# A change to a kernel

A Trainium2 kernel in raw Bass. Each change is traced through the code before it is run; then its result is given, and at the end why.

## The inputs

From the reference program:

~~~python
D_MODEL = 1024
BATCH = 1
SEQ = 512
DEPTH = 1
N_META = 16
D_MIX = D_MODEL
GLA_HEADS = 4
GLA_DK = D_MIX // 4 // GLA_HEADS
GLA_DV = D_MIX // 2 // GLA_HEADS
GLA_RANK = 16
GLA_TAU = 16.0
GLA_CHUNK = 64
GLA_PAD = GLA_CHUNK - N_META
SWA_HEADS = 8
SWA_KV_HEADS = 2
SWA_GROUP = SWA_HEADS // SWA_KV_HEADS
SWA_HD = D_MIX // 2 // SWA_HEADS
SWA_WINDOW = 128
SWA_BLOCK = 128
ROPE_DIM = SWA_HD // 4
ROPE_THETA = 500000.0
D_FF = 4 * D_MODEL
EPS = 1e-5
IN_SIZES = (GLA_HEADS * GLA_DK,
            GLA_HEADS * GLA_DK,
            GLA_HEADS * GLA_DV,
            GLA_HEADS * GLA_DV,
            GLA_RANK,
            SWA_HEADS * SWA_HD,
            SWA_KV_HEADS * SWA_HD,
            SWA_KV_HEADS * SWA_HD)
D_IN = sum(IN_SIZES)
MIX_WIDTH = D_MODEL
M_HEADS = 4
M_HEAD_DIM = (MIX_WIDTH // 2) // M_HEADS
M_WIDTH = M_HEADS * M_HEAD_DIM
CONV_WIDTH = 4
CHUNK = 64
D_HEADS = 4
D_HEAD_DIM = (MIX_WIDTH // 2) // (2 * D_HEADS)
D_WIDTH = D_HEADS * 2 * D_HEAD_DIM
def setup_inputs(seed=0):
    out = dict(first_inputs(seed))
    for name, value in second_inputs(seed + 1).items():
        if name != "x":
            out[name + "_2"] = value
    return out
def setup_inputs(seed=0):
    import zlib
    import numpy as np
    out = dict(_drawn_inputs(seed))
    spreads = {}
    factors = {'norm_mix_w': 3.104,
     'b_gate': 2.841,
     'gla_norm_w': 6.266,
     'sinks': 64.0,
     'norm_ff_w': 3.295,
     'final_norm_w': 2.853,
     'ada_b_2': 3.47,
     'norm1_g_2': 8.0,
     'conv_b_2': 48.141,
     'mlstm_norm_g_2': 8.0,
     'lambda_q1_2': 3.534,
     'lambda_k1_2': 3.298,
     'lambda_q2_2': 4.383,
     'lambda_k2_2': 3.769,
     'diff_norm_g_2': 8.0,
     'norm2_g_2': 8.0,
     'peer_w_query_2': 3.416,
     'peer_sub_keys_2': 3.419,
     'peer_u_2': 3.818,
     'peer_v_2': 3.409,
     'final_g_2': 8.394}
    for name, (base, spread) in spreads.items():
        noise = np.random.default_rng([zlib.crc32(name.encode()), seed]).standard_normal(out[name].shape)
        drawn = base * np.exp(spread * noise) if base else spread * noise
        out[name] = __import__('jax').numpy.asarray(drawn.astype(out[name].dtype))
    for name, factor in factors.items():
        out[name] = (out[name] * factor).astype(out[name].dtype)
    return out
~~~

## The kernel

This version passes the check below. Parts that the changes do not touch are left out, as marked.

~~~python
from contextlib import ExitStack
import numpy as np
import concourse.bass as bass
from concourse import mybir
F32 = mybir.dt.float32
U32 = mybir.dt.uint32
R32 = mybir.dt.float32r
BF16 = mybir.dt.bfloat16
ALU = mybir.AluOpType
ACT = mybir.ActivationFunctionType
AX = mybir.AxisListType.X
NT = 4
# ... lines 13 to 17 left out
COLS = [("ident", 128), ("mhalf", 4), ("mixw", 8), ("ffw", 8), ("n1g", 8), ("bgate", 2), ("adab", 48), ("ccol", 8),
        ("convw", 32), ("convb", 8), ("gbi", 1), ("gbf", 1), ("wgu", 256), ("cos", TA), ("sin", TA),
        ("rot", 128), ("masks", 8 * 128), ("wmask", 272), ("negm", 128), ("caus", 128), ("reset", TA),
        ("iota", 128), ("pidx", 1), ("sel", 512)]
COFF = {}
# ... lines 23 to 39 left out
NP_RING = 2
CW = 256
NU = 3
# ... lines 43 to 56 stand in the diff
class Marks(dict):
    counted = False
    def __missing__(self, key):
# ... lines 60 to 65 left out
class Lane:
    def __init__(self, e, own, sems, at):
        self.e, self.own, self.sems, self.at = e, own, sems, at
        self.n, self.passed, self.last = {}, {}, (None, 0)
    def mark(self, name=None, *key, by=1):
        name = name or self.own
        self.n[name] = self.n.get(name, 0) + by
        self.last = (self.sems[name], self.n[name])
        if name != self.own:
            self.at[(name, *key)] = self.last
        return self.sems[name], by
    def wait_ge(self, sem, value):
        if sem is not None and self.passed.get(sem.name, 0) < value:
            self.passed[sem.name] = value
            self.e.wait_ge(sem, value)
# ... lines 81 to 83 left out
STEPS = (
    "mm", "turn", "meta_t", "gl_mm", "gl_tr", "gl_st", "gl_o", "gl_ot", "sw_s", "sw_t", "sw_o", "adam", "ml_c",
    "ml_m", "ml_k", "ml_o", "df_s", "df_t", "df_o", "ot", "tk_s", "id_t", "w_t", "vm", "ada", "lo", "ms", "rows", "q",
    "qb", "lo_x", "meta_v", "ev_v", "gl_q", "gl_cp", "gl_dl", "gl_kh",
    "gl_S", "gl_og", "gl_ms", "gl_on", "sw_b", "sw_m", "sw_p", "mx_lo", "res", "adas", "ff_s", "ff_lo", "cv_0",
    "cv_y", "mg", "ml_b", "lam", "hn_s", "ml_d", "ml_w", "ml_h", "df_m", "df_p", "df_h", "o_lo", "tk_e", "tk_g",
# ... lines 90 to 93 left out
    "gw_t", "gw_c", "wn",
)
def build(nc, packs, rows, brows, x, meta, W, skT, ucols, utab, vtab, out):
    ctx = ExitStack()
    with ctx:
# ... lines 99 to 104 left out
        raw = sb("raw", NP_RING * 8 * CW)
# ... lines 106 to 109 left out
        sm = sb("small", 640)
# ... lines 111 to 143 left out
        A2b = cols[:, COFF["masks"][0]:COFF["masks"][0] + 1024]
# ... lines 145 to 182 left out
        Qd, Kd = (co(1024).rearrange("p (a c) -> p a c", a=2) for _ in range(2))
# ... lines 184 to 205 left out
        csil = sm[:, 96:104]
        acc = [col("reset", 0, 256), col("reset", 256, 512)]
        ones = col("rot")
        sc1 = sm[:, 104:112]
# ... lines 210 to 231 left out
        Pd = [co2(512) for _ in range(4)]
        aTt = [co2(512).rearrange("p (j c) -> p j c", j=4) for _ in range(2)]
        ho4, sqb = co2(2048).rearrange("p (t c) -> p t c", t=NT), co2(2048)
        ac, emc = sm[:, 128:144], sm[:, 144:160]
        dn = sm[:, 160:164]
        sel = cols[0:4, COFF["sel"][0]:COFF["sel"][0] + 512]
        dg8 = sm[:, 300:428]
        lt, ls = sm[:, 208:272], sm[:, 272:276]
        sc_m2.close()
        sc_c = scope()
# ... lines 242 to 247 stand in the diff
        c3 = Carve(big2, 12288, BIG2)
        skw = c3(2048)
# ... lines 250 to 261 stand in the diff
        wT = c3(256).rearrange("p (i k) -> p i k", i=2)
        gwT = c3(256).rearrange("p (i k) -> p i k", i=2)
        i1T = c3(256)
        i2b = c3(128).bitcast(BF16).rearrange("p (i k) -> p i k", i=2)
        actT0 = c3(256)
        gw = dead("sel", 512).rearrange("p (t k) -> p t k", t=NT)
        eid = dead("wgu", 256).bitcast(U32).rearrange("p (i k) -> p i k", i=2)
        eidf = dead("rot", 128)
# ... lines 270 to 278 stand in the diff
        actT1 = sb("actT1", 256)
        Adt = Aj[:, :].rearrange("p (t j) -> p j t", j=JC)
        Atd = Aj[:, :].rearrange("p (t j) -> p t j", j=JC)
        un = [raw[:, i * 1024:(i + 1) * 1024].rearrange("p (k c) -> p k c", k=8) for i in range(NU)]
        hb = hres[:, 0:1024]
        qslot = lambda t: [big2[:, 4096 + t * 2048 + i * 1024:5120 + t * 2048 + i * 1024] for i in range(2)]
# ... lines 285 to 292 stand in the diff
        NG = len(gs)
        slot_at, times, follows = [], [], []
        free, count = [], [0] * NG
# ... lines 296 to 303 left out
        sems = {n: ctx.enter_context(nc.semaphore(n))
                for n in (*OWN, *LANDED, *STEPS, *(f"l_g{i}" for i in range(NG)))}
        at = Marks()
# ... lines 307 to 316 left out
        def raw_of(n):
            name, i = order[n]
            return raw[:, (n % NP_RING) * 2048:(n % NP_RING) * 2048 + W[name][i].shape[1]]
# ... lines 320 to 323 left out
        def beside(*gens):
            gens = list(gens)
            while gens:
                for g in list(gens):
                    if next(g, "end") == "end":
# ... lines 329 to 333 left out
        def both(*gens):
            gens = list(gens)
            while gens:
                for g in list(gens):
                    if next(g, "end") == "end":
# ... lines 339 to 341 left out
        def ada_upto(name, i):
            u = unit[name, i] + 1
            return sum(o[0] == "ada" for o in order[:next(n for n, o in enumerate(order) if unit.get(o) == u)])
        def gathered(st, t, k):
            n = STAGES.index((st, t)) * NB + k
            return slot_at[n], (sems[f"l_g{slot_at[n]}"], 16 * times[n])
        def gather_before(st, t, k):
            n = follows[STAGES.index((st, t)) * NB + k]
# ... lines 350 to 352 left out
            return ("dot", pt, n % NB) if ps == "U" else ("vm", pt, n % NB)
        def pace(st, t, i):
            for what, a, z, first, last in BESIDE[st, t]:
# ... lines 356 to 364 stand in the diff
            return sems[f"l_pan{n % NP_RING}"], 16 * (n // NP_RING + 1)
        def both_of(f, g):
            def h(t):
# ... lines 368 to 370 left out
        def tensor_program(e):
# ... lines 372 to 465 left out
            def rope(i):
                xap, _, _, key = ropes[i]
# ... lines 468 to 620 left out
            for q in range(4):
# ... lines 622 to 627 left out
                for i in range(4):
                    pv = panel("ff2", 4 * q + i)
                    end = (q, i) == (3, 3)
                    for t in range(NT):
                        o = ring(("ff2", q, i, t), "ev_v", fb[:5] if end else fb)
                        c = slice(t * 128, (t + 1) * 128)
# ... lines 634 to 725 left out
            for k in range(8):
                o3, b, h4 = (hoM if k < 4 else hoD), k % 4, k % 4
                if k > 3:
                    P.wait_ge(*at["o_lo", k - 4])
                for t in range(NT):
                    ins = e.transpose(PS[b][:, t * 128:(t + 1) * 128], o3[:, t, h4 * 128:(h4 + 1) * 128], ident)
# ... lines 732 to 756 left out
                P.wait_ge(*at[held[b]])
            def turn(what, t, src, free):
                P.wait_ge(*at[held[4]])
# ... lines 760 to 766 stand in the diff
                    turn("gw_t", t, gw[:, t, :], ("gw_c", t))
            def dense(j):
                pair, c = j // 2, 256 * (j % 2)
# ... lines 770 to 787 left out
                                   rhs=Atd[:, 4 * g + q, :], start=True, stop=True)
                ins.then_inc(*P.mark("ex", r, g))
            def ext(s):
# ... lines 791 to 797 stand in the diff
                        c = (4 * g + q) % 128
                        ins = e.matmul(PS[6][:, q * 128:(q + 1) * 128], lhsT=identb[:, c:c + 1].to_broadcast([128, 128]),
                                       rhs=i2b[:, i, :], start=True, stop=True)
# ... lines 801 to 803 left out
            def beside_gathers(st, t, i):
                for what, a, z in pace(st, t, i):
                    if what == "topk":
                        a, z = scored(a), scored(z)
                    for n in range(a, z):
                        if what == "topk":
                            keys(*ranked(n))
                        elif what == "ids":
                            ids(RANKED[n])
                        elif what == "dense":
# ... lines 814 to 820 stand in the diff
                        beside_gathers(st, t, k)
                    P.wait_ge(*at["wgt", t])
                    turn("w_t", t, w_[:, t, :], ("w_c", t))
                    continue
                for m in range(32):
                    P.wait_ge(*at["wn", t, m // 2])
# ... lines 827 to 838 left out
        def vector_program(e):
# ... lines 840 to 876 left out
            def mean(st, eps):
                def f(t):
                    V.wait_ge(*at["ssq", st, t])
                    e.tensor_scalar(sm[:, t:t + 1], sm[:, t:t + 1], 1.0 / 1024.0, eps, ALU.mult, ALU.add
                                    ).then_inc(*V.mark("ms", st, t))
                return f
            def scaled(st, rows3):
                def f(t):
                    V.wait_ge(*at["rstd", st, t])
                    e.tensor_scalar(rows3[:, t, :], h3[:, t, :], sm[:, 8 + t:9 + t], None, ALU.mult
                                    ).then_inc(*V.mark("rows", st, t))
                return f
            def turned(st, scale, bias, q2):
                def f(t):
                    for g in range(2):
                        p = PS[6 + g][:, :].rearrange("p (k c) -> p k c", k=4)
                        q = q2[:, g * 512:(g + 1) * 512].rearrange("p (k c) -> p k c", k=4)
                        s_ = scale[:, 4 * g:4 * g + 4].rearrange("p (k o) -> p k o", o=1).to_broadcast([128, 4, 128])
# ... lines 895 to 899 left out
                        if bias is not None:
                            b_ = bias[:, 4 * g:4 * g + 4].rearrange("p (k o) -> p k o", o=1).to_broadcast([128, 4, 128])
# ... lines 902 to 920 left out
            e.tensor_scalar(sm[0:NM, 4:5], sm[0:NM, 4:5], 1.0 / 1024.0, 1e-5, ALU.mult, ALU.add).then_inc(*V.mark("meta_v", "m"))
            V.wait_ge(*at["meta_r", 2])
            e.tensor_scalar(mrow, mrow, sm[0:NM, 12:13], None, ALU.mult).then_inc(*V.mark("meta_v", "s"))
            mw = col("mixw").rearrange("p (k o) -> p k o", o=1).to_broadcast([128, 8, NM])
# ... lines 925 to 990 left out
            def gla():
# ... lines 992 to 1053 left out
                for c in range(NT):
# ... lines 1055 to 1063 left out
                    e.tensor_reduce(s4, sq.rearrange("p (h v) -> p h v", h=4), AX, ALU.add).then_inc(*V.mark())
# ... lines 1065 to 1073 left out
            def swa(g):
# ... lines 1075 to 1077 left out
                for n in range(NT):
# ... lines 1079 to 1089 left out
                    e.tensor_reduce(mx, Sa[:, :, w0:272], AX, ALU.max).then_inc(*V.mark())
# ... lines 1091 to 1261 left out
            def head_norm(i, o3, dst, gate, eps, s4, r4):
# ... lines 1263 to 1265 left out
                e.tensor_reduce(s4, sqb.rearrange("p (n c) -> p n c", c=128), AX, ALU.add).then_inc(*V.mark())
# ... lines 1267 to 1271 left out
                ov = o3.rearrange("p t (h c) -> p (t h) c", h=4)
                V.wait_ge(*at["hn_r", i, 3])
                e.tensor_tensor(ov, ov, r4.rearrange("p (n o) -> p n o", o=1).to_broadcast([128, 16, 128]), ALU.mult
# ... lines 1275 to 1277 left out
            def mlstm():
                for h in range(4):
# ... lines 1280 to 1296 left out
                    for pr in range(2):
# ... lines 1298 to 1311 left out
                        e.tensor_tensor(hoM[:, 2 * pr:2 * pr + 2, h * 128:(h + 1) * 128], p2[:, :, 0:128],
                                        d2.rearrange("p (t o) -> p t o", o=1).to_broadcast([128, 2, 128]), ALU.mult
                                        ).then_inc(*V.mark("ml_h", h, pr))
                        yield
                yield from head_norm("m", hoM, hoM, mo.rearrange("p t (h c) -> p (t h) c", h=4), 1e-6, sm[:, 176:192],
                                     sm[:, 192:208])
            def diff(i2):
                so = sm[:, 276 + 12 * i2:288 + 12 * i2]
                P0, P1 = Pd[2 * i2], Pd[2 * i2 + 1]
                b0, b1 = 3 + 2 * i2, 4 + 2 * i2
                for t in range(NT):
                    n = (t + 1) * 128
                    for h in (i2, i2 + 2):
# ... lines 1325 to 1328 left out
                        for p, b in ((0, b0), (1, b1)):
                            e.tensor_reduce(so[:, p:p + 1], PS[b][:, 0:n], AX, ALU.max).then_inc(*V.mark())
# ... lines 1331 to 1348 left out
            beside(head_norm("d", ho4, hoD, dg8.rearrange("p (o c) -> p o c", o=1).to_broadcast([128, 16, 128]), 1e-6,
                             sm[:, 428:444], sm[:, 444:460]))
# ... lines 1351 to 1357 left out
            def modulated(t):
                V.wait_ge(*at["rstd", "N", t])
                e.scalar_tensor_tensor(out=h2[:, t, :], in0=h3[:, t, :], scalar=sm[:, 8 + t:9 + t], in1=A2b, op0=ALU.mult,
# ... lines 1361 to 1365 left out
            def top16(vals, src, idx, done=None):
                e.max(vals[:, 0:8], src).then_inc(*V.mark())
                V.wait_ge(*V.last)
                e.max_index(idx[:, 0:8], vals[:, 0:8], src).then_inc(*V.mark())
                V.wait_ge(*V.last)
                e.match_replace(src, vals[:, 0:8], src, -3.0e38).then_inc(*V.mark())
                V.wait_ge(*V.last)
# ... lines 1373 to 1425 stand in the diff
                e.tensor_copy(sm[:, 128:136], fv[:, :, 0]).then_inc(*V.mark())
                V.wait_ge(*V.last)
                e.tensor_tensor(gv_, fv, sm[:, 128:136].rearrange("p (h o) -> p h o", o=1).to_broadcast([128, 8, 16]), ALU.subtract
                                ).then_inc(*V.mark("tk_g", t, 0))
                V.wait_ge(*at["tk_x", t])
                e.tensor_reduce(sm[:, 136:144], gv_, AX, ALU.add).then_inc(*V.mark())
                V.wait_ge(*V.last)
                e.reciprocal(sm[:, 136:144], sm[:, 136:144]).then_inc(*V.mark())
                V.wait_ge(*V.last)
                e.tensor_tensor(gv_, gv_, sm[:, 136:144].rearrange("p (h o) -> p h o", o=1).to_broadcast([128, 8, 16]), ALU.mult
                                ).then_inc(*V.mark("tk_g", t, 1))
# ... lines 1437 to 1440 left out
            first_head(7)
            def take_ids(t):
                V.wait_ge(*at["id_t", t])
# ... lines 1444 to 1452 stand in the diff
                    return
                pr = g // 2 - 1
                iot = iotaf[:, r * JC:(r + 1) * JC].rearrange("p (o j) -> p o j", o=1).to_broadcast([128, 8, JC])
                own = i1T[:, 8 * pr:8 * pr + 8].rearrange("p (c o) -> p c o", o=1).to_broadcast([128, 8, JC])
                V.wait_ge(*V.last)
                e.tensor_tensor(jm.rearrange("p (c j) -> p c j", j=JC), iot, own, ALU.is_equal).then_inc(*V.mark())
                V.wait_ge(*V.last)
                V.wait_ge(*at["ex", r, 2 * pr + 1])
                e.tensor_tensor(jm, jm, PS[(5, 7)[pr % 2]][:, :], ALU.mult).then_inc(*V.mark("ex_p", (r, pr)))
                V.wait_ge(*V.last)
                e.tensor_reduce((actT0, actT1)[r][:, 8 * pr:8 * pr + 8], jm.rearrange("p (c j) -> p c j", j=JC), AX, ALU.add
                                ).then_inc(*V.mark())
                if r and pr % 16 == 15:
                    i = pr // 16
                    c = slice(128 * i, 128 * (i + 1))
# ... lines 1468 to 1471 left out
                    V.wait_ge(*at["wn", i, 15])
                    e.tensor_tensor(wT[:, i, :], actT0[:, c], gwT[:, i, :], ALU.mult).then_inc(*V.mark("w_c", 2 + i))
            def finish(t):
                V.wait_ge(*at["vm", t, 127])
                V.wait_ge(*V.last)
                for hf in range(2):
                    ins = e.tensor_tensor(jk2[:, hf * 512:(hf + 1) * 512], PS[hf][:, :], g2b[:, hf * 512:(hf + 1) * 512], ALU.mult)
# ... lines 1479 to 1482 left out
                e.tensor_tensor(hb, hb, jk2, ALU.add).then_inc(*V.mark())
                V.wait_ge(*V.last)
                e.tensor_tensor_reduce(out=jk2, in0=hb, in1=hb, scale=1.0, scalar=0.0, op0=ALU.mult, op1=ALU.add,
                                       accum_out=sm[:, 0:1]).then_inc(*V.mark())
                V.wait_ge(*V.last)
                e.tensor_scalar(sm[:, 0:1], sm[:, 0:1], 1.0 / 1024.0, 1e-6, ALU.mult, ALU.add).then_inc(*V.mark("fin_m", t))
            def finish_out(t):
# ... lines 1490 to 1496 stand in the diff
                        if what == "topk":
                            next(rankings)
                        elif what == "ids":
# ... lines 1500 to 1506 stand in the diff
                        if t and k == 0:
                            finish(0)
                        if t and k == 40:
                            finish_out(0)
                        i, landed = gathered(st, t, k)
                        V.wait_ge(*landed)
# ... lines 1513 to 1518 stand in the diff
                    e.tensor_tensor(w_[:, t, :], w_[:, t, :], gw[:, t, :], ALU.mult).then_inc(*V.mark("wgt", t))
                    V.wait_ge(*at["w_t", t])
# ... lines 1521 to 1530 left out
        def scalar_program(e):
# ... lines 1532 to 1537 left out
            def rounded(u):
                o = next(o for o in unit if unit[o] == u)
                n = slot_of[o]
                hi, _ = halves_of(o)
# ... lines 1542 to 1545 left out
                e.activation(hi, raw_of(n), ACT.Copy).then_inc(*A.mark("hi", u))
# ... lines 1547 to 1549 left out
            def sums(st, junk, after):
                def f(t):
                    A.wait_ge(*after(t))
                    A.wait_ge(*A.last)
                    e.activation(junk, h3[:, t, :], ACT.Square, accum_out=sm[:, t:t + 1]).then_inc(*A.mark("ssq", st, t))
                return f
            def halves(st, s, q2, after):
                def f(t):
                    for g in range(2):
                        p = (PS[6 + g][:, :] if q2 is None else q2[:, g * 512:(g + 1) * 512]).rearrange("p (k c) -> p k c", k=4)
                        A.wait_ge(*at[after, st, t, g])
                        if st == "N" and t >= 2:
                            e.activation(h2T[g][:, :, (t - 2) * 128:(t - 1) * 128], p, ACT.Copy).then_inc(*A.mark())
                        e.activation(s.xh3[:, 4 * g:4 * g + 4, t * 128:(t + 1) * 128], p, ACT.Copy).then_inc(*A.mark("hi_x", st, t, g))
# ... lines 1564 to 1567 left out
            e.activation(sa.xh[:, 8 * TA:NX], zpad, ACT.Copy).then_inc(*A.mark())
            e.activation(sa.xl[:, 8 * TA:NX], zpad, ACT.Copy).then_inc(*A.mark())
            stA = [sums("A", junkA, lambda t: (sems[f"l_x{t}"], 16)), None, None, halves("A", sa, qA, "q")]
            for t in range(NT + 3):
                step(stA, t)
                if t == 0:
                    e.dma_start(cols[:, cut0:NCOL], packs[:, cut0:NCOL]).then_inc(sems["l_pack1"], 16)
                    e.dma_start(rowb[:, :], rows.to_broadcast([128, NROW])).then_inc(sems["l_rows"], 16)
# ... lines 1576 to 1579 left out
            e.activation(junkA[0:NM, :], mrow, ACT.Square, accum_out=sm[0:NM, 4:5]).then_inc(*A.mark("meta", 1))
            A.wait_ge(*at["meta_v", "q"])
            e.activation(sa.xh3[:, :, TX:TA], qm, ACT.Copy).then_inc(*A.mark("meta", "h"))
            fence(0)
            A.wait_ge(sems["l_pack1"], 16)
            def evict(key, dst, z, c0, c1_, fn=ACT.Copy):
                A.wait_ge(*at[("mm", *key)])
                e.activation(dst, PS[bank_of[key]][0:z, c0:c1_], fn).then_inc(*A.mark("ev_a", *key))
            def evict_rows(key, dst, c, n=CW, take=0, fn=ACT.Copy):
# ... lines 1589 to 1612 left out
            def gla():
# ... lines 1614 to 1635 left out
                e.activation(sm[:, 16:24], bc[:, :, 127], ACT.Exp, scale=1.0 / 16.0).then_inc(*A.mark("gl_el", 2))
# ... lines 1637 to 1654 left out
            def swa(g):
                Sa, PT, B, p0 = Sg[g], PTg[g], (4 + 2 * g, 5 + 2 * g), 64 * g
                mx, ng, Z, es_ = (sm[:, 64 + 16 * g + 4 * i:68 + 16 * g + 4 * i] for i in range(4))
                for n in range(NT):
# ... lines 1659 to 1667 left out
                    for bi, c0, w in [(0, 0, 128)] * (n > 0) + [(1, 128, 128), (2, 256, NM)]:
# ... lines 1669 to 1672 left out
                        e.activation(PT[bi][0:w, 0:512], PS[b][0:w, :], ACT.Copy).then_inc(*A.mark("sw_c", g, n, bi))
# ... lines 1674 to 1676 left out
                    e.activation(mixT[p0:p0 + 64, 4:8, n * 128:(n + 1) * 128], PS[b][p0:p0 + 64, :].rearrange("p (j c) -> p j c", j=4),
                                 ACT.Copy).then_inc(*A.mark("sw_x", g, n))
# ... lines 1679 to 1682 left out
            for k in range(8):
                e.activation(sb_.xh3[:, k, 0:TX], mixT[:, k, :], ACT.Copy).then_inc(*A.mark("mx_hi", k))
# ... lines 1685 to 1695 left out
            for i, dst in enumerate((g1b, B2b[:, :], A2b, g2b[:, :], n2row)):
                e.dma_start(dst, brows[:, i * 1024:(i + 1) * 1024].to_broadcast([128, 1024])).then_inc(sems["l_bro"], 16)
            stH = [sums("H1", jkH, lambda t: at["ev_v", "ff2", 3, 3, t]), sums("H", jkH, lambda t: at["rows", "H1", t]), None, None,
                   halves("H", sb_, qH, "qb")]
            for q in range(4):
                for i in range(4):
                    panel("ff1", 4 * q + i)
                    for j in range(2):
# ... lines 1704 to 1713 left out
                        e.activation(AH[:, f, :], w2, ACT.Copy).then_inc(*A.mark("ff_hi", q, f))
# ... lines 1715 to 1722 left out
            for i in range(4):
                panel("w2", i)
                for j in range(2):
# ... lines 1726 to 1729 left out
                    e.activation(ub[:, ch % 2, 3:515], PS[bank_of[key]][:, :], ACT.Copy).then_inc(*A.mark("cv_u", *key))
# ... lines 1731 to 1734 left out
            for i, name, dst, fn in ((10, "dv", dv, ACT.Copy), (12, "mo", mo, ACT.Sigmoid)):
# ... lines 1736 to 1749 left out
            def head_norm(i, o3):
                A.wait_ge(*at["hn_in", i])
                e.activation(sqb, o3.rearrange("p t c -> p (t c)"), ACT.Square).then_inc(*A.mark("hn_a", i))
# ... lines 1753 to 1766 left out
            def diff(i2):
                so = sm[:, 276 + 12 * i2:288 + 12 * i2]
                b0, b1 = 3 + 2 * i2, 4 + 2 * i2
                prev = None
                for t in range(NT):
                    n = (t + 1) * 128
                    for h in (i2, i2 + 2):
# ... lines 1774 to 1785 left out
                        e.activation(aTt[i2].rearrange("p j c -> p (j c)")[:, 0:n], PS[b0][:, 0:n], ACT.Copy
# ... lines 1787 to 1794 left out
            for k in range(8):
                A.wait_ge(*at["ot", k])
                e.activation(sc_.xh3[:, k, 0:TX], PS[k % 4][:, :], ACT.Copy).then_inc(*A.mark("o_hi", k))
# ... lines 1798 to 1800 left out
            order_of_keys = [(0, h) for h in range(8)] + [ranked(n) for n in range(24)]
            def keys(t, h):
                n = order_of_keys.index((t, h))
                A.wait_ge(*at["tk_s", t, h])
                if n > 1:
                    A.wait_ge(*at[("tk_f", *order_of_keys[n - 2])])
                e.activation(sS[h % 2], PS[4][:, 0:256], ACT.Copy).then_inc(*A.mark("tk_c", t, h))
            def weights(t):
# ... lines 1809 to 1814 stand in the diff
                    evict(("wq", 2 * i + a, 0), qT[:, :, 2 * i + a, :], 128, 0, TX)
# ... lines 1816 to 1822 stand in the diff
                    if pair == JC // 2:
                        A.wait_ge(*at["ex", 0, 63])
                    A.wait_ge(*at["dn", j])
                    jl = 2 * pair % JC
                    e.activation(Adt[:, jl:jl + 2, :], PS[2 + pair % 2][:, :].rearrange("p (j t) -> p j t", j=2), ACT.Copy
                                 ).then_inc(*A.mark("dv", pair))
            def ext(s):
                r, g = divmod(s, 65)
# ... lines 1831 to 1838 left out
                elif r:
                    pass
                if r and g in (33, 64):
                    i = 0 if g == 33 else 1
                    c = slice(128 * i, 128 * (i + 1))
                    A.wait_ge(*at["dot", 2 + i, 127])
                    e.activation(actT0[:, c], actT0[:, c], ACT.Gelu).then_inc(*A.mark("gelu", 2 + i))
            def take_gates(t):
                if t >= 2:
                    A.wait_ge(*at["gw_t", t])
                    e.activation(gwT[:, t - 2, :], PS[4][:, 0:128], ACT.Copy).then_inc(*A.mark("gw_c", t))
            def beside_gathers(st, t, i):
                for what, a, z in pace(st, t, i):
                    if what == "topk":
                        for n in range(scored(a), scored(z)):
# ... lines 1854 to 1861 stand in the diff
                            dense(n)
                        else:
                            ext(n)
            def windows(t, s):
# ... lines 1866 to 1868 left out
                    A.wait_ge(*at[("vm", t, 8 * s - 9) if s > 1 else ("vm", t - 1, 119 + 8 * s)])
                e.activation(dst, wT[:, t % 2, :].rearrange("p (j m) -> p j m", j=4)[:, :, 2 * s:2 * s + 2], ACT.Copy
                             ).then_inc(*A.mark("wn", t, s))
# ... lines 1872 to 1877 stand in the diff
                    continue
                for m in range(32):
                    if m == 0:
# ... lines 1881 to 1884 left out
        def gpsimd_program(e):
            G = Lane(e, "pool", sems, at)
            def fence(k):
                at["fence", k, "pool"] = G.last
                G.wait_ge(*G.last)
                for x in ("vec", "act", "pe"):
                    G.wait_ge(*at["fence", k, x])
            def power(dst, src, p, n):
                return e.tensor_tensor(dst, src, mh[0:p, 0:n], ALU.pow)
            def rstd(st):
                def f(t):
                    G.wait_ge(*at["ms", st, t])
                    power(sm[:, 8 + t:9 + t], sm[:, t:t + 1], 128, 1).then_inc(*G.mark("rstd", st, t))
                return f
            G.wait_ge(sems["l_pack0"], 16)
            for t in range(NT + 3):
                step([None, rstd("A"), None, None], t)
            G.wait_ge(*at["meta_v", "m"])
            power(sm[0:NM, 12:13], sm[0:NM, 4:5], NM, 1).then_inc(*G.mark("meta_r", 2))
            fence(0)
            fence(1)
            def gla():
# ... lines 1907 to 1910 left out
                def decay(i):
                    s = LEVELS[i]
                    b3 = bxf.rearrange("p (n s) -> p n s", s=2 * s)
                    if i:
                        G.wait_ge(*at["gl_ex", i - 1])
                    e.tensor_tensor(Df.rearrange("p (n s) -> p n s", s=2 * s), b3,
                                    b3[:, :, s - 1:s].to_broadcast([128, 512 // s, 2 * s]), ALU.subtract).then_inc(*G.mark("gl_d", i))
                e.memset(Am, 0.0).then_inc(*G.mark())
                e.memset(St, 0.0).then_inc(*G.mark("gl_z", 0))
                decay(0)
                for li in range(nl + 1):
                    if li < nl:
                        k_in = Ks if (li + 1) % 2 else Kd
                        G.wait_ge(*at["gl_ex", li])
                        if li > 0:
                            G.wait_ge(*at["gl_mm", li - 1, NT - 1])
                        e.tensor_tensor(k_in, gkT, Efv, ALU.mult).then_inc(*G.mark("gl_k", li + 1))
# ... lines 1928 to 1932 left out
                ss4, r4 = sm[:, 32:48], sm[:, 48:64]
                for c in range(NT):
                    G.wait_ge(*at["gl_ms", c])
                    power(r4[:, 4 * c:4 * c + 4], ss4[:, 4 * c:4 * c + 4], 128, 4).then_inc(*G.mark("gl_r", c))
# ... lines 1937 to 1947 left out
            def head_norm(i, s4, r4):
                for k in range(4):
                    G.wait_ge(*at["hn_s", i, k])
                    power(r4[:, 4 * k:4 * k + 4], s4[:, 4 * k:4 * k + 4], 128, 4).then_inc(*G.mark("hn_r", i, k))
            head_norm("m", sm[:, 176:192], sm[:, 192:208])
            fence(6)
            head_norm("d", sm[:, 428:444], sm[:, 444:460])
# ... lines 1955 to 1958 left out
            e.memset(win, 0.0).then_inc(*G.mark())
# ... lines 1960 to 1965 left out
            def gather(st, t, k, idx):
                i, _ = gathered(st, t, k)
                before = gather_before(st, t, k)
                for m in (fresh[i] if before is None else (at[before],)):
                    G.wait_ge(*m)
                e.indirect_dma_start(gs[i], None, utab if st == "U" else vtab, bass.IndirectOffsetOnAxis(ap=idx, axis=0)
                                     ).then_inc(sems[f"l_g{i}"], 16)
            def rstd_out(t):
                G.wait_ge(*at["fin_m", t])
                power(sm[:, 8:9], sm[:, 0:1], 128, 1).then_inc(*G.mark("fin_r", t))
            for st, t in STAGES:
                for k in range(NB):
# ... lines 1978 to 1984 stand in the diff
                        G.wait_ge(*at["id_c", t])
                        gather(st, t, k, eidT[:, t, 32 * j + m:32 * j + m + 1])
            rstd_out(NT - 1)
        def sync_program(e):
# ... lines 1989 to 2012 left out
            for j in range(NJ):
                if j >= NU:
                    D.wait_ge(*at["dn", j - NU])
                e.dma_start(raw[:, (j % NU) * 1024:(j % NU + 1) * 1024], ucols[:, j * 1024:(j + 1) * 1024]
# ... lines 2017 to 2025 left out
        at.counted = True
        block = ctx.enter_context(nc.Block())
        @block.sync
        def _(e):
            sync_program(e)
        @block.scalar
        def _(e):
            scalar_program(e)
        @block.gpsimd
        def _(e):
            gpsimd_program(e)
        @block.vector
        def _(e):
            vector_program(e)
        @block.tensor
        def _(e):
            tensor_program(e)
def shape_constants():
# ... lines 2044 to 2074 left out
    c["iota"] = np.tile(np.arange(128, dtype=np.float32), (128, 1))
# ... lines 2076 to 2093 left out
    A = np.asarray
# ... lines 2095 to 2124 left out
    P = {
        "w1": [pad(glr)] + cut(gq) + cut(gk) + cut(sqp) + [np.concatenate([sk_, sv_], 1)] + cut(gv_) + cut(gr_),
        "wo1": cut(wop),
        "ff1": cut(ff1),
        "ff2": [ff2[q * 1024:(q + 1) * 1024, h * CW:(h + 1) * CW] for q in range(4) for h in range(4)],
        "ada": cut(ada),
# ... lines 2131 to 2152 left out
~~~

## The check

Each version is built for the chip and then run in the instruction-level simulator with its race detector on. The run must end, and the outputs must be finite and agree with the reference within bounds. A version can fail by a data race, a semaphore race, a deadlock, NaN or inf, wrong values, a read of memory that it has not written, or a refusal by the build. The simulator fills memory that was never written with NaN and refuses most reads of bytes that still belong to an earlier tile.

## Change 1, to the kernel above

~~~diff
--- before.py
+++ after.py
@@ -43,14 +43,14 @@
 JC = 64
 NJ = 128
 NB = 128
-RANKED = (2, 3, 1)
+RANKED = (0, 2, 3, 1)
 BESIDE = {
-    ("U", 0): [("topk", 0, 18, 4, 124), ("dense", 0, 56, 0, 127)],
-    ("V", 0): [("topk", 18, 72, 0, 31), ("ids", 0, 1, 5, 5), ("ids", 1, 2, 19, 19), ("dense", 56, 64, 0, 7),
-               ("ext", 0, 33, 7, 31)],
-    ("U", 1): [("ids", 2, 3, 8, 8), ("ext", 33, 65, 0, 44), ("dense", 64, 106, 45, 127)],
-    ("V", 1): [("dense", 106, 128, 0, 13), ("ext", 65, 106, 14, 31)],
-    ("V", 2): [("ext", 106, 130, 0, 10)],
+    ("U", 0): [("topk", 0, 22, 10, 124), ("ids", 0, 1, 12, 12), ("ids", 1, 2, 122, 122), ("dense", 0, 64, 0, 127)],
+    ("V", 0): [("topk", 22, 40, 0, 14), ("topk", 40, 60, 15, 31), ("ids", 2, 3, 17, 17), ("ext", 0, 33, 1, 15),
+               ("ext", 33, 65, 18, 31)],
+    ("U", 1): [("ids", 3, 4, 8, 8), ("dense", 64, 124, 0, 127)],
+    ("V", 1): [("dense", 124, 128, 0, 2), ("ext", 65, 118, 3, 31)],
+    ("V", 2): [("ext", 118, 130, 0, 6)],
     ("V", 3): [],
 }
 STAGES = (("U", 0), ("V", 0), ("U", 1), ("V", 1), ("V", 2), ("V", 3))
@@ -242,6 +242,8 @@
         sc_ = Split(sc_c, "c")
         h2 = big2[:, 0:4096].rearrange("p (t d) -> p t d", t=NT)
         qT = big2[:, 4096:12288].rearrange("p (t a c) -> p t a c", t=NT, a=16)
+        fhi, fhf = A2b[:, 768:896].bitcast(U32), A2b[:, 896:960].bitcast(BF16)
+        sif = sm[:, 536:600].bitcast(BF16).rearrange("p (a h k) -> p a h k", a=2, h=4)
         gtmp, j2 = big2[:, 16712:16968], big2[:, 14336:15360]
         dead = lambda name, n, at=0: cols[:, COFF[name][0] + at:COFF[name][0] + at + n]
         h2T = [rowb[:, o:o + 1024].rearrange("p (k c) -> p k c", k=4) for o in (0, 2048)]
@@ -250,12 +252,9 @@
         sk = skw.rearrange("p (a c) -> p a c", a=16)
         svv = c3(32).rearrange("p (a k) -> p a k", a=2)
         siv = c3(32).bitcast(U32).rearrange("p (a k) -> p a k", a=2)
-        sif = c3(32).rearrange("p (a k) -> p a k", a=2)
         fv = c3(128).rearrange("p (h k) -> p h k", h=8)
         fpo = c3(128).bitcast(U32)
-        fhi = c3(32).bitcast(U32)
-        fhf = c3(32)
-        es = c3(32)
+        es = c3(128)
         act = c3(256).rearrange("p (i k) -> p i k", i=2)
         w_ = c3(256).rearrange("p (i k) -> p i k", i=2)
         eidT = c3(512).bitcast(U32).rearrange("p (t k) -> p t k", t=NT)
@@ -270,9 +269,11 @@
         jk2 = dead("cos", 1024)
         win = dead("wmask", 1024)
         sS = [A2b[:, 0:256], A2b[:, 256:512]]
-        cand, oh, jm = A2b[:, 512:768], A2b[:, 512:1024], A2b[:, 512:1024]
+        cand, jm = A2b[:, 512:768], A2b[:, 512:1024]
+        oh = jk2.bitcast(BF16)
         iota, iotaf, pidx = col("iota", 0, 16), col("iota"), col("pidx")
         identb = sm[:, 464:528].bitcast(BF16)
+        iotab = sm[:, 528:536].bitcast(BF16)
         sc_c.close()
         Aj = sb("Aj", 256 * JC)
         Ir = sb("Ir", 1024)
@@ -285,8 +286,8 @@
         gs, comes = [], []
         for n, slots in ((0, [B2b[:, :], big2[:, 2048:3072], big2[:, 3072:4096], hres[:, 1024:2048], hres[:, 2048:3072],
                               hres[:, 3072:4096]]),
-                         (6, [raw[:, 3072:4096]]), (7, qslot(0)), (176, qslot(2)), (256, qslot(3)),
-                         (288, [*qslot(1), skw[:, 0:1024], skw[:, 1024:2048]])):
+                         (6, [raw[:, 3072:4096]]), (7, qslot(0)), (128, qslot(2)), (200, qslot(3)),
+                         (264, [*qslot(1), skw[:, 0:1024], skw[:, 1024:2048]])):
             for g in slots:
                 gs.append(g)
                 comes.append(n)
@@ -356,9 +357,10 @@
                 if first <= i <= last:
                     yield what, a + (z - a) * (i - first) // (last - first + 1), a + (z - a) * (i - first + 1) // (last - first + 1)
         def ranked(n):
-            return RANKED[n // 8], n % 8
+            return RANKED[n // 8 + 1], n % 8
         def scored(n):
-            return min(-(-n // 3) + 1, 24) if n else 0
+            b, r = divmod(n, 20)
+            return min(8 * b + ((r + 1) // 2 if r <= 8 else 4 + max(0, r - 9) // 2) + 1, 24) if n else 0
         ropes = [(sqT[:, i, :], 0, TX, ("ev_v", "sq", i, 0)) for i in range(4)]
         ropes += [(skT1[:, 0:TX], 0, TX, ("ev_v", "sk", 0)), (skT1[:, TX:TA], TX, TA, ("ev_v", "sk", 1))]
         def landed_panel(n):
@@ -760,7 +762,7 @@
                 held[4] = free
                 e.transpose(PS[4][:, 0:128], src, ident).then_inc(*P.mark(what, t))
             def ids(t):
-                P.wait_ge(*at["tk_e", t, 7])
+                P.wait_ge(*at["tk_e", t, 1])
                 turn("id_t", t, eidf, ("id_c", t))
                 if t >= 2:
                     P.wait_ge(*at["tk_g", t, 1])
@@ -791,7 +793,7 @@
                 r, g = divmod(s, 65)
                 if g < 64:
                     i, t = g // 32, 2 + g // 32
-                    P.wait_ge(*at["tk_e", t, 7])
+                    P.wait_ge(*at["tk_e", t, 1])
                     if s:
                         P.wait_ge(*at[("ex_a", r, g - 1) if g else ("ex_a", r - 1, 63)])
                     for q in range(4):
@@ -814,7 +816,6 @@
                             dense(n)
                         else:
                             ext(n)
-            ids(0)
             for st, t in STAGES:
                 if st == "U":
                     for k in range(NB):
@@ -1373,53 +1374,73 @@
                 e.max(vals[:, 8:16], src).then_inc(*V.mark())
                 V.wait_ge(*V.last)
                 e.max_index(idx[:, 8:16], vals[:, 8:16], src).then_inc(*(V.mark(*done) if done else V.mark()))
-            def topk_parts(t, h):
+            def rank_keys(t, h):
                 ss_ = sS[h % 2]
                 V.wait_ge(*at["tk_c", t, h])
                 for p in range(2):
                     V.wait_ge(*V.last)
                     top16(svv[:, p, :], ss_[:, p * 128:(p + 1) * 128], siv[:, p, :], ("tk_f", t, h) if p else None)
-                yield
-                V.wait_ge(*V.last)
-                e.tensor_copy(sif, siv).then_inc(*V.mark())
+            def rank_pairs(t, h):
+                V.wait_ge(*V.last)
+                e.tensor_copy(sif[:, :, h % 4, :], siv).then_inc(*V.mark())
                 e.tensor_tensor(cand.rearrange("p (i j) -> p i j", i=16),
                                 svv[:, 0, :].rearrange("p (k o) -> p k o", o=1).to_broadcast([128, 16, 16]),
                                 svv[:, 1, :].rearrange("p (o k) -> p o k", o=1).to_broadcast([128, 16, 16]), ALU.add
                                 ).then_inc(*V.mark())
                 V.wait_ge(*V.last)
-                fpo_h = fpo[:, 16 * h:16 * h + 16]
-                top16(fv[:, h, :], cand, fpo_h)
+                top16(fv[:, h, :], cand, fpo[:, 16 * h:16 * h + 16])
+            def decode(t, f):
+                places = fpo[:, 64 * f:64 * f + 64]
+                V.wait_ge(*at["wn", "iota"])
+                V.wait_ge(*V.last)
+                e.tensor_scalar(fhi[:, 0:64], places, 4, None, ALU.logical_shift_right).then_inc(*V.mark())
+                e.tensor_scalar(fhi[:, 64:128], places, 15, None, ALU.bitwise_and).then_inc(*V.mark())
+                V.wait_ge(*V.last)
+                e.tensor_copy(fhf, fhi).then_inc(*V.mark())
+                V.wait_ge(*V.last)
+                o3 = oh.rearrange("p (n i) -> p n i", i=16)
+                e.tensor_tensor(o3, fhf.rearrange("p (n o) -> p n o", o=1).to_broadcast([128, 128, 16]),
+                                iotab.rearrange("p (o i) -> p o i", o=1).to_broadcast([128, 128, 16]), ALU.is_equal).then_inc(*V.mark())
+                V.wait_ge(*V.last)
+                o4 = oh.rearrange("p (a n i) -> p a n i", a=8, i=16)
+                e.tensor_tensor(o4, o4, sif.rearrange("p a h (o k) -> p (a h) o k", o=1).to_broadcast([128, 8, 16, 16]), ALU.mult
+                                ).then_inc(*V.mark())
+                V.wait_ge(*V.last)
+                e.tensor_reduce(es, o3, AX, ALU.add).then_inc(*V.mark())
                 yield
                 V.wait_ge(*V.last)
-                e.tensor_scalar(fhi[:, 0:16], fpo_h, 4, None, ALU.logical_shift_right).then_inc(*V.mark())
-                e.tensor_scalar(fhi[:, 16:32], fpo_h, 15, None, ALU.bitwise_and).then_inc(*V.mark())
-                V.wait_ge(*V.last)
-                e.tensor_copy(fhf, fhi).then_inc(*V.mark())
-                V.wait_ge(*V.last)
-                e.tensor_tensor(oh.rearrange("p (n i) -> p n i", i=16), fhf.rearrange("p (n o) -> p n o", o=1).to_broadcast([128, 32, 16]),
-                                iota.rearrange("p (o i) -> p o i", o=1).to_broadcast([128, 32, 16]), ALU.is_equal).then_inc(*V.mark())
-                V.wait_ge(*V.last)
-                o4 = oh.rearrange("p (a n i) -> p a n i", a=2, i=16)
-                e.tensor_tensor(o4, o4, sif.rearrange("p a (o k) -> p a o k", o=1).to_broadcast([128, 2, 16, 16]), ALU.mult
-                                ).then_inc(*V.mark())
-                V.wait_ge(*V.last)
-                e.tensor_reduce(es, oh.rearrange("p (n i) -> p n i", i=16), AX, ALU.add).then_inc(*V.mark())
-                V.wait_ge(*V.last)
                 if t:
-                    V.wait_ge(*at["id_t", (0, *RANKED)[RANKED.index(t)]])
-                e.scalar_tensor_tensor(out=eidf[:, 16 * h:16 * h + 16], in0=es[:, 0:16], scalar=128.0, in1=es[:, 16:32], op0=ALU.mult,
-                                       op1=ALU.add).then_inc(*V.mark())
+                    V.wait_ge(*at["id_t", RANKED[RANKED.index(t) - 1]])
+                c = slice(64 * f, 64 * f + 64)
+                e.scalar_tensor_tensor(out=eidf[:, c], in0=es[:, 0:64], scalar=128.0, in1=es[:, 64:128], op0=ALU.mult, op1=ALU.add
+                                       ).then_inc(*V.mark())
                 V.wait_ge(*V.last)
                 if t < 2:
-                    e.tensor_copy(eid[:, t, 16 * h:16 * h + 16], eidf[:, 16 * h:16 * h + 16]).then_inc(*V.mark("tk_e", t, h))
+                    e.tensor_copy(eid[:, t, c], eidf[:, c]).then_inc(*V.mark("tk_e", t, f))
                 else:
-                    e.tensor_copy(i2b[:, t - 2, 16 * h:16 * h + 16], es[:, 16:32]).then_inc(*V.mark("tk_e", t, h))
-                if h == 7:
-                    topk_end(t)
+                    e.tensor_copy(i2b[:, t - 2, c], es[:, 64:128]).then_inc(*V.mark("tk_e", t, f))
                 yield
+            def ranking_parts():
+                for n in range(24):
+                    t, h = ranked(n)
+                    rank_keys(t, h)
+                    yield
+                    rank_pairs(t, h)
+                    yield
+                    if h % 4 == 3:
+                        d = decode(t, h // 4)
+                        next(d)
+                        yield
+                        next(d)
+                        if h == 7:
+                            topk_end(t)
+                        yield
             def first_head(h):
-                for _ in topk_parts(0, h):
-                    pass
+                rank_keys(0, h)
+                rank_pairs(0, h)
+                if h % 4 == 3:
+                    for _ in decode(0, h // 4):
+                        pass
             def topk_end(t):
                 gv_ = gw[:, t, :].rearrange("p (h k) -> p h k", h=8)
                 V.wait_ge(*V.last)
@@ -1444,9 +1465,10 @@
                 e.tensor_copy(eidT[:, t, :], PS[4][:, 0:128]).then_inc(*V.mark("id_c", t))
                 if t >= 2:
                     V.wait_ge(*V.last)
-                    e.tensor_scalar(fpo, eidT[:, t, :], 7, None, ALU.logical_shift_right).then_inc(*V.mark())
+                    own = i1T[:, (t - 2) * 128:(t - 1) * 128]
+                    e.tensor_scalar(own.bitcast(U32), eidT[:, t, :], 7, None, ALU.logical_shift_right).then_inc(*V.mark())
                     V.wait_ge(*V.last)
-                    e.tensor_copy(i1T[:, (t - 2) * 128:(t - 1) * 128], fpo).then_inc(*V.mark())
+                    e.tensor_copy(own, own.bitcast(U32)).then_inc(*V.mark())
             def ext(s):
                 r, g = divmod(s, 65)
                 if g < 2 or g % 2:
@@ -1490,7 +1512,7 @@
                 V.wait_ge(*at["fin_r", t])
                 e.scalar_tensor_tensor(out=hb, in0=hb, scalar=sm[:, 8:9], in1=row("fg"), op0=ALU.mult, op1=ALU.mult
                                        ).then_inc(*V.mark("fin_o", t))
-            rankings = (None for n in range(24) for _ in topk_parts(*ranked(n)))
+            rankings = ranking_parts()
             def beside_gathers(st, t, i):
                 for what, a, z in pace(st, t, i):
                     for n in range(a, z):
@@ -1500,7 +1522,6 @@
                             take_ids(RANKED[n])
                         elif what == "ext":
                             ext(n)
-            take_ids(0)
             for st, t in STAGES:
                 if st == "U":
                     for k in range(NB):
@@ -1513,6 +1534,8 @@
                         V.wait_ge(*V.last)
                         e.tensor_tensor_reduce(out=jk2, in0=gs[i], in1=h2[:, t, :], scale=1.0, scalar=0.0, op0=ALU.mult, op1=ALU.add,
                                                accum_out=act[:, t, k:k + 1]).then_inc(*V.mark("dot", t, k))
+                        if (t, k) == (0, 8):
+                            topk_end(0)
                         beside_gathers(st, t, k)
                     V.wait_ge(*at["gelu", t])
                     V.wait_ge(*V.last)
@@ -1809,6 +1832,7 @@
                 A.wait_ge(*at["tk_g", t, 0])
                 e.activation(gw[:, t, :], gw[:, t, :], ACT.Exp).then_inc(*A.mark("tk_x", t))
             e.activation(identb, ident, ACT.Copy).then_inc(*A.mark())
+            e.activation(iotab, iota, ACT.Copy).then_inc(*A.mark("wn", "iota"))
             for i in range(8):
                 panel("wq", i, last=(i == 7))
                 for a in range(2):
@@ -1816,7 +1840,6 @@
                 if i:
                     keys(0, i - 1)
             keys(0, 7)
-            weights(0)
             def dense(j):
                 if j % 2:
                     pair = j // 2
@@ -1854,8 +1877,8 @@
                             keys(*ranked(n))
                     for n in range(a, z):
                         if what == "topk":
-                            if n % 24 == 23:
-                                weights(RANKED[n // 24])
+                            if n % 20 == 19:
+                                weights(RANKED[n // 20 + 1])
                         elif what == "ids":
                             take_gates(RANKED[n])
                         elif what == "dense":
@@ -1872,6 +1895,8 @@
             for st, t in STAGES:
                 if st == "U":
                     for k in range(NB):
+                        if (t, k) == (0, 8):
+                            weights(0)
                         beside_gathers(st, t, k)
                     A.wait_ge(*at["dot", t, 127])
                     e.activation(w_[:, t, :], act[:, t, :], ACT.Gelu).then_inc(*A.mark("gelu", t))
@@ -1978,7 +2003,7 @@
                     if (st, t, k) == ("U", 1, 32) or (t >= 2 and k == 40):
                         rstd_out(t - 1)
                     if st == "U":
-                        G.wait_ge(*at["tk_e", t, k // 16])
+                        G.wait_ge(*at["tk_e", t, k // 64])
                         gather(st, t, k, eid[:, t, k:k + 1])
                     else:
                         m, j = divmod(k, 4)
~~~

### Trace

1. Hunks in order.
- RANKED gains a leading 0, and BESIDE is repaced: topk runs 0-60, ids 0-4.
- `fhi` and `fhf` move into A2b[768:960]. `sif` becomes bf16 at sm[536:600], holding 4 heads.
- The c3 carve drops sif, fhi and fhf, and es grows 32->128.
- `oh` moves to jk2 as bf16. `iotab` is sm[528:536].
- Gather slots open at 128/200/264.
- `ranked` and `scored` are rewritten.
- PE waits `tk_e` part 1 instead of 7, and the up-front `ids(0)` goes.
- Vector: topk_parts becomes rank_keys/rank_pairs/decode, take_ids shifts inside i1T, and topk_end(0) moves to U0 k=8.
- Scalar: iotab is written with mark ("wn","iota"), weights(0) moves to k=8, and weights come every 20 units.
- Pool waits `tk_e[t, k//64]`.

2. Space. Removed from c3 are 32 (sif) + 32 (fhi) + 32 (fhf) = 96 words. Added by es are 128-32 = 96. The carve is neutral. `sm` is 640 wide and the new names end at 600. iotab is 8 words = 16 bf16, and sif is 64 words = 128 bf16 = 2*4*16. fhi is 128 u32, and fhf is 64 words = 128 bf16. oh needs 128*16 = 2048 bf16 = 1024 words = jk2. All shapes close. Hidden users of sm[528:600] are not printed.

3. Does decode compute the right ids? Places of 4 heads give hi in columns 0:64 and lo in 64:128. `o4` has a=8, index (a h), and sif merged as (a h) has strides 64 and 16, so it matches. Values up to 127 are exact in bf16, and each one-hot sum has one nonzero term. `es[:, 0:64]*128 + es[:, 64:128]` in fp32 stays below 2^24. Correct.

4. Is iotab written before it is read? Scalar writes it with `A.mark("wn", "iota")` before the wq panels, and decode waits on `at["wn", "iota"]`. Later wn values shift by one, but readers take them through `at`. Closed.

5. Does jm (A2b[512:1024]) clash with fhi, fhf or cand? All are vector-written, and both ext and decode start with `V.wait_ge(*V.last)`. Across decode's yield only es is live, and neither ext nor the dots touch it. jk2 is scratch for dots, and oh is fully consumed before the yield. Closed.

6. fpo now lives across heads until decode. The old take_ids wrote fpo; the new one uses `own`, the i1T slice of its own t, converted in place after a V.last wait. fv of t=0 must survive until topk_end(0) at k=8, and topk starts at i=10. Closed.

7. Unit count. ranking_parts yields keys and pairs per head (16) plus 2 per decode (4) = 20 per t, 60 in all. BESIDE gives 22+18+20 = 60. The `n % 20 == 19` test hits the unit that calls topk_end. Closed.

8. `scored(n)` says how many heads PE and scalar have issued by unit n. Is it monotone? `b, r = divmod(n, 20)`, value 8b + inner + 1.
- n=0: 1//2=0, giving 1 (no `if n` guard now; see step 9).
- n=8: 4+1 = 5. n=9, 10: 5. n=11: 4+1+1 = 6. n=17: 4+8//2+1 = 9.
- n=18: 4+9//2+1 = 4+4+1 = 9.
- n=19: 4+10//2+1 = 4+5+1 = 10.
- n=20: b=1, r=0: 8+0+1 = 9.
- n=21: 8+(2//2)+1 = 10.

The value falls from 10 at n=19 to 9 at n=20. It is not monotone.

9. Correction on n=0: the new body is `return min(...) if n else 0`, since the conditional covers the whole return. scored(0)=0, so head 0 is issued at the first unit. That part closes.

10. Does pace stop on n=19 and n=20? For ("topk", 0, 22, 10, 124) there are 115 steps, and the end value at i is 22*(i-9)//115.
- i=108: 2178//115 = 18. i=109: 2200//115 = 19. So (a,z) = (18,19): range(9,10) issues head 9.
- i=114: 2310//115 = 20. So (19,20): range(10,9) is empty.
- i=119: 2420//115 = 21, with 20 before it. So (20,21): range(9,10) issues head 9 again.

Head 9 is ranked(9) = (RANKED[2], 1) = (3, 1). It is issued twice, by PE (`a, z = scored(a), scored(z)`, then `keys(*ranked(n))`) and by scalar (`range(scored(a), scored(z))`).

11. Other boundaries. In V0, i=14 goes 38->40, with scored 17 and 17, skipping 39. At the end 58->60 is capped at 24. Only the first boundary repeats.

12. Effect of the repeat. `mark` stores `self.at[(name, *key)] = self.last`, so a second mark under ("tk_s",3,1) overwrites the first. Scalar is emitted before tensor, yet it waits on tensor's marks. `at.counted = True` stands just before the block, which points to a counting pass whose final values are what scalar reads. The value held is the second one. Scalar's first keys(3,1) at i=109 runs `A.wait_ge(*at["tk_s", t, h])` and waits for the increment PE makes at i=119.

13. Can PE reach i=119 meanwhile? Scalar's topk loops stand before its dense in beside_gathers, so scalar is stopped with its dense from i=109 on unissued. Dense units in U0 are 64*(i+1)//128: j=54 is issued at i=109, and j up to 59 by i=119, with j=58 at i=117. Their pairs are 27, 28, 29 on PS[2 + pair % 2], two banks. Pair 27 finishes with j=55 at i=111, and its eviction is scalar's `dv`, behind the stopped wait. Pair 29 reuses bank 3, so PE must wait for it before i=119; the wait lines of PE's dense are left out, but the bank needs one. PE's second keys(3,1) also needs PS[4] emptied, and `at["tk_c",3,1]` is scalar's second mark, later still. Scalar waits on PE and PE waits on scalar. The cycle does not depend on timing.

14. Vector and Pool do not break it: neither increments tk_s or dv. Vector's later rank_keys waits on tk_c from scalar and stops as well.

15. The operands, carve, decode arithmetic and buffer reuse held. The certain fault is the dip of scored at 19->20, met with unit steps in U0. It gives a double issue of one head and a wait on a mark that comes only after the waiter. The forecast is a deadlock. If the unseen bookkeeping differed, the duplicate alone might be harmless, which leaves some chance of a pass.

Verdict before the run: it deadlocks (chance of passing: 8 in 100).

### Result

The version deadlocked.

~~~text
DeadlockException: Deadlock detected!
simulate(): machine quiescent with 8 timeline(s) still parked — deadlock:
  Core 0: ACT waits for PE, PE waits for ACT.
  Core 0: ACT is stuck at I-1672 (EventSemaphore, just before kernel.py:1830): tk_s (Sem139) is 18 and must be >= 19. PE I-18262 (Matmult, kernel.py:747) would add 1, but comes 10 instructions after I-18251, where PE is stuck; 14 more instructions would add to it.
  Core 0: PE is stuck at I-18251 (EventSemaphore, just before kernel.py:777): dv (Sem230) is 27 and must be >= 28. ACT I-1675 (Activation, kernel.py:1850) would add 1, but comes 2 instructions after I-1672, where ACT is stuck; 36 more instructions would add to it.
  Core 0: PL is stuck at I-3206 (RegisterMove, just before kernel.py:1996): dot (Sem187) is 115 and must be >= 116. DVE I-22070 (ISA, kernel.py:1535) would add 1, but comes 5 instructions after I-9238, where DVE is stuck; 142 more instructions would add to it.
  Core 0: DVE is stuck at I-9238 (TensorReduce, kernel.py:1452): tk_x (Sem218) is 1 and must be >= 2. ACT I-1677 (Activation, kernel.py:1833) would add 1, but comes 3 instructions after I-1672, where ACT is stuck; 2 more instructions would add to it.
  Core 0: SP is stuck at I-377 (DMACopy, kernel.py:2041): dn (Sem229) is 58 and must be >= 59. PE I-18259 (Matmult, kernel.py:777) would add 1, but comes 8 instructions after I-18251, where PE is stuck; 69 more instructions would add to it.
~~~

## Trying a fix

Steps 8, 10, 12 and 13 found it: `scored` dips from 10 at 19 to 9 at 20, so head (3, 1) is issued twice. The message agrees: ACT has `tk_s` 18 and needs 19, PE has `dv` 27 and needs 28. A repair can cap a block's second four heads at four.

~~~diff
--- before.py
+++ after.py
@@ -361,5 +361,5 @@
         def scored(n):
             b, r = divmod(n, 20)
-            return min(8 * b + ((r + 1) // 2 if r <= 8 else 4 + max(0, r - 9) // 2) + 1, 24) if n else 0
+            return min(8 * b + ((r + 1) // 2 if r <= 8 else 4 + min(4, (r - 9) // 2)) + 1, 24) if n else 0
         ropes = [(sqT[:, i, :], 0, TX, ("ev_v", "sq", i, 0)) for i in range(4)]
         ropes += [(skT1[:, 0:TX], 0, TX, ("ev_v", "sk", 0)), (skT1[:, TX:TA], TX, TA, ("ev_v", "sk", 1))]
~~~

With the cap, `scored` gives 9 at 17 through 20 and 10 at 21, never falls, and still stays one head ahead of `rank_keys`. All 24 heads are issued once, so `tk_s` and `tk_c` marks are unique and the cycle is gone. No storage changes. The remaining risk is what the early stop hid: the slots opened at 128, 200 and 264, whose `fresh` waits are left out, and accuracy. The printed orders of `ids`, `ext` and `decode` look consistent. Chance of passing: 86 in 100.

The patched version passed the check.

The run confirms that the deadlock is gone and that the slot openings, `fresh` waits and accuracy, which the forecast left open, pass the check; the patched version was not run on a chip. The patch cures the fault: `min(4, ...)` changes only where one block's count ran past its eight heads. It takes back no part of the change. No other printed place needs mending.

## Why change 1 failed

`scored` must not fall from one count at which `pace` stops to a later one, because PE and ACT both issue heads over `range(scored(a), scored(z))`. The dip from 39 to 40 repeats no head, since `pace` skips 39. The rule comes from the code. Before the change, `min(-(-n // 3) + 1, 24)` rose or stayed level at every n, so each head was issued once. These waits are in the program itself, so a chip would hang too; the Trainium skill's page "Debugging Trainium Hangs" names unsatisfiable semaphore waits as a cause.

The trace in hindsight. The trace's forecast was right. Steps 8 and 10 decided it. Step 14 is false in "Vector's later rank_keys waits on tk_c from scalar and stops as well": DVE parks earlier, at k=114, where unit 19 runs `topk_end`, with `tk_x` 1 of 2; unit 20 would rank head 8, already copied. Step 8's reading of n=0 was put right in step 9. Step 12 inferred the counting pass from `at.counted`, and step 13 assumed PE's unprinted wait in `dense`; the message bears out both. Step 2's doubt about other users of sm[528:600] is not settled by the failing run, though the patched version keeps that layout and passes.

To carry over. When a change rewrites a cumulative function that several engine programs use as `range(f(a), f(z))`, tabulate it across every block boundary and check that it never falls between the counts at which the ranges start and end. When one range ends on the higher value and a later range climbs from the lower one, an item is repeated, and a mark stored by key then names the later increment. A function that never falls at all repeats no item under any pacing whose ranges follow one another without overlap.
